# A change to a kernel

A Trainium2 kernel in Tile. Each change is traced through the code before it is run; then its result is given, and at the end why.

## The reference

~~~python
import math
import jax, jax.numpy as jnp
from jax import lax
import numpy as np
D_MODEL = 1024
BATCH = 1
SEQ = 256
DEPTH = 2
N_MIXERS = 2
N_SSD_LAYERS = (DEPTH + 1) // 2
N_SC_LAYERS = DEPTH // 2
RMS_EPS = 1e-5
D_FF = 2816
SSD_EXPAND = 2
SSD_D_INNER = SSD_EXPAND * D_MODEL
SSD_HEAD_DIM = 64
SSD_N_HEADS = SSD_D_INNER // SSD_HEAD_DIM
SSD_N_GROUPS = 4
SSD_HEADS_PER_GROUP = SSD_N_HEADS // SSD_N_GROUPS
SSD_D_STATE = 128
SSD_CONV_W = 4
SSD_CHUNK = 128
SSD_CONV_DIM = SSD_D_INNER + 2 * SSD_N_GROUPS * SSD_D_STATE
SSD_IN_DIM = SSD_D_INNER + SSD_CONV_DIM + SSD_N_HEADS
SSD_DT_MIN = 1e-3
SSD_DT_MAX = 1e-1
SC_CONV_W = 3
kernel_name = "hybrid_ssd_shortconv_macaron"
def rmsnorm(x, w):
    xf = x.astype(jnp.float32)
    inv = lax.rsqrt(jnp.mean(xf * xf, axis=-1, keepdims=True) + RMS_EPS)
    return (xf * inv).astype(x.dtype) * w
def swiglu(h, w_gate, w_up, w_down):
    return (jax.nn.silu(h @ w_gate) * (h @ w_up)) @ w_down
def causal_dwconv(u, w):
    k_w = w.shape[0]
    s = u.shape[1]
    upad = jnp.pad(u, ((0, 0), (k_w - 1, 0), (0, 0)))
    out = upad[:, 0:s] * w[0]
    for k in range(1, k_w):
        out = out + upad[:, k:k + s] * w[k]
    return out
def causal_decay(a_cs):
    t = a_cs.shape[-1]
    seg = a_cs[..., :, None] - a_cs[..., None, :]
    mask = jnp.tril(jnp.ones((t, t), dtype=bool))
    return jnp.exp(jnp.where(mask, seg, -jnp.inf))
def ssd_chunked(x, dt, a, bm, cm):
    b, s = x.shape[0], x.shape[1]
    nc = s // SSD_CHUNK
    G, E, P, L = SSD_N_GROUPS, SSD_HEADS_PER_GROUP, SSD_HEAD_DIM, SSD_CHUNK
    x_dt = x.astype(jnp.float32) * dt[..., None]
    xc = x_dt.reshape(b, nc, L, G, E, P)
    ac = (dt * a).reshape(b, nc, L, G, E).transpose(0, 3, 4, 1, 2)
    bc = bm.astype(jnp.float32).reshape(b, nc, L, G, SSD_D_STATE)
    cc = cm.astype(jnp.float32).reshape(b, nc, L, G, SSD_D_STATE)
    a_cs = jnp.cumsum(ac, axis=-1)
    lmat = causal_decay(a_cs)
    cb = jnp.einsum("bclgn,bcsgn->bgcls", cc, bc)
    y_diag = jnp.einsum("bgcls,bgecls,bcsgep->bclgep", cb, lmat, xc)
    decay_states = jnp.exp(a_cs[..., -1:] - a_cs)
    states = jnp.einsum("bclgn,bgecl,bclgep->bcgepn", bc, decay_states, xc)
    states = jnp.concatenate([jnp.zeros_like(states[:, :1]), states], axis=1)
    chunk_tot = jnp.pad(a_cs[..., -1], ((0, 0), (0, 0), (0, 0), (1, 0)))
    decay_chunk = causal_decay(jnp.cumsum(chunk_tot, axis=-1))
    new_states = jnp.einsum("bgezc,bcgepn->bzgepn", decay_chunk, states)
    prev_states = new_states[:, :-1]
    y_off = jnp.einsum("bclgn,bcgepn,bgecl->bclgep", cc, prev_states, jnp.exp(a_cs))
    return (y_diag + y_off).reshape(b, s, SSD_N_HEADS, P)
def ssd_mixer(h, w_in, conv_w, conv_b, dt_bias, a_log, d_skip, norm_w, w_out):
    b, s, _ = h.shape
    zxbcdt = h @ w_in
    z = zxbcdt[..., :SSD_D_INNER]
    xbc = zxbcdt[..., SSD_D_INNER:SSD_D_INNER + SSD_CONV_DIM]
    dt_raw = zxbcdt[..., SSD_D_INNER + SSD_CONV_DIM:]
    xbc = jax.nn.silu(causal_dwconv(xbc, conv_w) + conv_b)
    gn = SSD_N_GROUPS * SSD_D_STATE
    xs = xbc[..., :SSD_D_INNER].reshape(b, s, SSD_N_HEADS, SSD_HEAD_DIM)
    bm = xbc[..., SSD_D_INNER:SSD_D_INNER + gn].reshape(b, s, SSD_N_GROUPS, SSD_D_STATE)
    cm = xbc[..., SSD_D_INNER + gn:].reshape(b, s, SSD_N_GROUPS, SSD_D_STATE)
    dt = jax.nn.softplus(dt_raw.astype(jnp.float32) + dt_bias.astype(jnp.float32))
    a = -jnp.exp(a_log.astype(jnp.float32))
    y = ssd_chunked(xs, dt, a, bm, cm)
    y = y + xs.astype(jnp.float32) * d_skip.astype(jnp.float32)[:, None]
    y = y.reshape(b, s, SSD_D_INNER)
    g = y * jax.nn.silu(z.astype(jnp.float32))
    gg = g.reshape(b, s, SSD_N_GROUPS, SSD_D_INNER // SSD_N_GROUPS)
    gg = gg * lax.rsqrt(jnp.mean(gg * gg, axis=-1, keepdims=True) + RMS_EPS)
    g = gg.reshape(b, s, SSD_D_INNER).astype(h.dtype) * norm_w
    return g @ w_out
def shortconv_mixer(h, w_in, conv_w, w_out):
    bcu = h @ w_in
    bg = bcu[..., :D_MODEL]
    cg = bcu[..., D_MODEL:2 * D_MODEL]
    u = bcu[..., 2 * D_MODEL:]
    v = causal_dwconv(cg * u, conv_w)
    return (bg * v) @ w_out
def setup_inputs(seed: int = 0) -> dict:
    key = jax.random.key(seed)
    ks = jax.random.split(key, 20)
    f32 = jnp.float32
    nrm = lambda k, shape, fan_in: jax.random.normal(k, shape, f32) * (fan_in ** -0.5)
    x = jax.random.normal(ks[0], (BATCH, SEQ, D_MODEL), f32)
    norm_w = 1.0 + 0.01 * jax.random.normal(ks[1], (DEPTH, 3, D_MODEL), f32)
    ffn_w_gate = nrm(ks[2], (DEPTH, 2, D_MODEL, D_FF), D_MODEL)
    ffn_w_up = nrm(ks[3], (DEPTH, 2, D_MODEL, D_FF), D_MODEL)
    ffn_w_down = nrm(ks[4], (DEPTH, 2, D_FF, D_MODEL), D_FF)
    ssd_w_in = nrm(ks[5], (N_SSD_LAYERS, D_MODEL, SSD_IN_DIM), D_MODEL)
    ssd_conv_w = nrm(ks[6], (N_SSD_LAYERS, SSD_CONV_W, SSD_CONV_DIM), SSD_CONV_W)
    ssd_conv_b = 0.01 * jax.random.normal(ks[7], (N_SSD_LAYERS, SSD_CONV_DIM), f32)
    dt0 = jnp.exp(jax.random.uniform(ks[8], (N_SSD_LAYERS, SSD_N_HEADS), f32)
                  * (math.log(SSD_DT_MAX) - math.log(SSD_DT_MIN)) + math.log(SSD_DT_MIN))
    ssd_dt_bias = dt0 + jnp.log(-jnp.expm1(-dt0))
    ssd_a_log = jnp.log(jax.random.uniform(ks[9], (N_SSD_LAYERS, SSD_N_HEADS), f32, 1.0, 16.0))
    ssd_d = 1.0 + 0.1 * jax.random.normal(ks[10], (N_SSD_LAYERS, SSD_N_HEADS), f32)
    ssd_norm_w = 1.0 + 0.01 * jax.random.normal(ks[11], (N_SSD_LAYERS, SSD_D_INNER), f32)
    ssd_w_out = nrm(ks[12], (N_SSD_LAYERS, SSD_D_INNER, D_MODEL), SSD_D_INNER)
    sc_w_in = nrm(ks[13], (N_SC_LAYERS, D_MODEL, 3 * D_MODEL), D_MODEL)
    sc_conv_w = nrm(ks[14], (N_SC_LAYERS, SC_CONV_W, D_MODEL), SC_CONV_W)
    sc_w_out = nrm(ks[15], (N_SC_LAYERS, D_MODEL, D_MODEL), D_MODEL)
    final_norm_w = 1.0 + 0.01 * jax.random.normal(ks[16], (D_MODEL,), f32)
    return {"x": x, "norm_w": norm_w, "ffn_w_gate": ffn_w_gate, "ffn_w_up": ffn_w_up,
            "ffn_w_down": ffn_w_down, "ssd_w_in": ssd_w_in, "ssd_conv_w": ssd_conv_w,
            "ssd_conv_b": ssd_conv_b, "ssd_dt_bias": ssd_dt_bias, "ssd_a_log": ssd_a_log,
            "ssd_d": ssd_d, "ssd_norm_w": ssd_norm_w, "ssd_w_out": ssd_w_out,
            "sc_w_in": sc_w_in, "sc_conv_w": sc_conv_w, "sc_w_out": sc_w_out,
            "final_norm_w": final_norm_w}
def reference(x, norm_w, ffn_w_gate, ffn_w_up, ffn_w_down, ssd_w_in, ssd_conv_w, ssd_conv_b,
              ssd_dt_bias, ssd_a_log, ssd_d, ssd_norm_w, ssd_w_out, sc_w_in, sc_conv_w,
              sc_w_out, final_norm_w):
    for i in range(DEPTH):
        x = x + 0.5 * swiglu(rmsnorm(x, norm_w[i, 0]), ffn_w_gate[i, 0], ffn_w_up[i, 0], ffn_w_down[i, 0])
        h = rmsnorm(x, norm_w[i, 1])
        j = i // N_MIXERS
        if i % N_MIXERS == 0:
            mix = ssd_mixer(h, ssd_w_in[j], ssd_conv_w[j], ssd_conv_b[j], ssd_dt_bias[j],
                            ssd_a_log[j], ssd_d[j], ssd_norm_w[j], ssd_w_out[j])
        else:
            mix = shortconv_mixer(h, sc_w_in[j], sc_conv_w[j], sc_w_out[j])
        x = x + mix
        x = x + 0.5 * swiglu(rmsnorm(x, norm_w[i, 2]), ffn_w_gate[i, 1], ffn_w_up[i, 1], ffn_w_down[i, 1])
    return rmsnorm(x, final_norm_w)
_drawn_inputs = setup_inputs
def setup_inputs(seed=0):
    import zlib
    import numpy as np
    out = dict(_drawn_inputs(seed))
    spreads = {}
    factors = {'norm_w': 2.96,
     'ssd_conv_b': 4.222,
     'ssd_norm_w': 21.238,
     'final_norm_w': 32.724,
     'ssd_d': 8.0}
    for name, (base, spread) in spreads.items():
        noise = np.random.default_rng([zlib.crc32(name.encode()), seed]).standard_normal(out[name].shape)
        drawn = base * np.exp(spread * noise) if base else spread * noise
        out[name] = __import__('jax').numpy.asarray(drawn.astype(out[name].dtype))
    for name, factor in factors.items():
        out[name] = (out[name] * factor).astype(out[name].dtype)
    return out
~~~

## The kernel

This version passes the check below.

~~~python
from contextlib import ExitStack
import numpy as np
import concourse.bacc as bacc
import concourse.bass as bass
import concourse.tile as tile
from concourse import mybir
from concourse._compat import with_exitstack
from concourse.bass_utils import run_bass_kernel_spmd
F32 = mybir.dt.float32
F32R = mybir.dt.float32r
AF = mybir.ActivationFunctionType
ALU = mybir.AluOpType
P = 128
T = 256
D = 1024
DFF = 2816
KD = D // P
KF = DFF // P
NH = 32
DI = 2048
EPS = 1e-5
UNIT = 8 * P
C_NORM = 0
C_FINAL = C_NORM + 48
C_SSDN = C_FINAL + 8
C_CW = C_SSDN + 16
C_CB = C_CW + 96
C_SCW = C_CB + 24
C_DSK = C_SCW + 24
C_DTB = C_DSK + 16
C_ALOG = C_DTB + 32
C_ALL = C_ALOG + 32
def tile_order():
    o = []
    def col(a, c, ks, w=P):
        o.extend((a, k * P, c, w) for k in ks)
    def heads(cols, nk, last):
        for a, c in cols:
            col(a, c, range(nk - last))
        for a, c in cols:
            col(a, c, range(nk - last, nk))
    def ffn(i, j, first=False):
        g, u, d = f"gate{i}{j}", f"up{i}{j}", f"down{i}{j}"
        if first:
            for k in range(KD):
                col(g, 0, [k])
                col(u, 0, [k])
        else:
            heads([(g, 0), (u, 0)], KD, 2)
        for m in range(1, KF):
            col(g, m * P, range(KD))
            col(u, m * P, range(KD))
        heads([(d, 0), (d, P)], KF, 2)
        for m in range(2, KD):
            col(d, m * P, range(KF))
    ffn(0, 0, True)
    s = "ssd_in"
    b0, c0 = DI + DI, DI + DI + 512
    heads([(s, b0), (s, c0)], KD, 1)
    col(s, DI + 3072, range(KD), NH)
    for g in range(1, 4):
        col(s, b0 + g * P, range(KD))
        col(s, c0 + g * P, range(KD))
    for step in SSD_STEPS:
        kind, h = step[0], int(step[1])
        if kind in "xz":
            col(s, (DI if kind == "x" else 0) + (2 * h + int(step[2])) * P, range(KD))
        if kind == "o":
            for k, m in out_order(h, int(step[2])):
                col("ssd_out", m * P, [k])
    ffn(0, 1)
    ffn(1, 0)
    s = "sc_in"
    heads([(s, 0), (s, D), (s, 2 * D)], KD, 2)
    for m in range(1, KD):
        for b in range(3):
            col(s, b * D + m * P, range(KD))
    heads([("sc_out", 0), ("sc_out", P)], KD, 2)
    for m in range(2, KD):
        col("sc_out", m * P, range(KD))
    ffn(1, 1)
    return o
SSD_STEPS = (
    "d0 d1 x00 x01 z00 x10 x11 c0 z01 d2 x20 x21 t0 c1 x30 x31 z10 d3 x40 x41 t1 z11 x50 x51 c2 "
    "x60 x61 c3 x70 x71 "
    "e0 z20 u0 e1 z21 u1 y0 t2 z30 e2 z31 u2 y1 t3 z40 e3 z41 u3 n0 y2 t4 z50 r0 e4 z51 u4 y3 t5 "
    "o00 e5 o01 u5 n1 o02 y4 t6 z60 r1 e6 z61 u6 y5 o03 t7 z70 e7 z71 u7 n2 o10 y6 o11 r2 y7 o12 o13 "
    "n3 o20 o21 r3 o22 o23 o30 o31 o32 o33"
).split()
SILU_TILES = 4
RELU_HEADS = 2
def out_order(g, q):
    ks = range(4 * g, 4 * g + 4)
    if g < 3:
        return [(ks[q], m) for m in range(KD)]
    return [(k, m) for k in ks for m in (2 * q, 2 * q + 1)]
def units():
    us, cur, w, cap = [], [], 0, 2 * P
    for t in tile_order():
        if w + t[3] > cap:
            us.append(cur)
            cur, w = [], 0
            cap = 2 * P if len(us) < KD else UNIT
        cur.append(t)
        w += t[3]
    us.append(cur)
    return us
class Weights:
    LOOK = 2
    RAW = 5
    def __init__(self, nc, pool, flat, us):
        self.nc, self.pool, self.flat, self.us = nc, pool, flat, us
        self.raw, self.parts = {}, {}
        self.loaded = self.split_to = self.cur = self.idx = 0
        self.off = 0
    def load(self):
        u = self.loaded
        w = sum(t[3] for t in self.us[u])
        r = self.pool.tile([P, UNIT], F32, tag="raw", name=f"raw{u}", bufs=self.RAW)
        src = self.flat[self.off : self.off + P * w].rearrange("(p c) -> p c", p=P)
        self.nc.sync.dma_start(r[:, :w], src)
        self.off += P * w
        self.raw[u] = (r, w)
        self.loaded += 1
    def split(self):
        u = self.split_to
        while self.loaded <= min(u + self.RAW - 1, len(self.us) - 1):
            self.load()
        r, w = self.raw.pop(u)
        hi = self.pool.tile([P, UNIT], F32R, tag="whi", name=f"whi{u}", bufs=self.LOOK + 2)
        lo = self.pool.tile([P, UNIT], F32R, tag="wlo", name=f"wlo{u}", bufs=self.LOOK + 2)
        self.nc.scalar.copy(hi[:, :w], r[:, :w])
        self.nc.vector.tensor_sub(lo[:, :w], r[:, :w], hi[:, :w].bitcast(F32))
        self.parts[u] = (hi, lo)
        self.split_to += 1
    def next(self, a, r0, c0):
        if self.idx == len(self.us[self.cur]):
            self.parts.pop(self.cur)
            self.cur += 1
            self.idx = 0
        while self.split_to <= min(self.cur + self.LOOK, len(self.us) - 1):
            self.split()
        u = self.us[self.cur]
        t = u[self.idx]
        assert t[:3] == (a, r0, c0), (t, a, r0, c0)
        o = sum(x[3] for x in u[: self.idx])
        self.idx += 1
        hi, lo = self.parts[self.cur]
        return hi[:, o : o + t[3]], lo[:, o : o + t[3]]
@with_exitstack
def trunk(ctx: ExitStack, tc: tile.TileContext, xT, flat, par, cst, out):
    nc = tc.nc
    vec, act, pe = nc.vector, nc.scalar, nc.tensor
    const = ctx.enter_context(tc.tile_pool(name="const", bufs=1))
    wp = ctx.enter_context(tc.tile_pool(name="wp", bufs=2))
    big = ctx.enter_context(tc.tile_pool(name="big", bufs=1))
    tmp = ctx.enter_context(tc.tile_pool(name="tmp", bufs=2))
    psum = ctx.enter_context(tc.tile_pool(name="psum", bufs=1, space=bass.MemoryType.PSUM))
    dram = ctx.enter_context(tc.tile_pool(name="dram", bufs=1, space=bass.MemoryType.DRAM))
    W = Weights(nc, wp, flat, units())
    xa = const.tile([P, KD + KD * T], F32, tag="x", name="x")
    x = xa[:, KD:].rearrange("p (k t) -> p k t", k=KD)
    pr = const.tile([P, C_ALL], F32, tag="pr", name="pr")
    cs = const.tile([P, 3, P], F32, tag="cs", name="cs")
    meanD = const.tile([P, P], F32, tag="meanD", name="meanD")
    vec.memset(meanD, 1.0 / D)
    epst = const.tile([P, 1], F32, tag="eps", name="eps")
    vec.memset(epst, EPS)
    cuts = [0] + [KD + k * T for k in (1, 2, 4, 6, 8)]
    for a, b in zip(cuts, cuts[1:]):
        W.load()
        nc.sync.dma_start(xa[:, a:b], xT[:, a:b])
    nc.sync.dma_start(pr, par)
    nc.sync.dma_start(cs, cst)
    ident, tri, tris = cs[:, 0], cs[:, 1], cs[:, 2]
    ones = const.tile([P, 2], F32, tag="ones", name="ones")
    vec.memset(ones, 1.0)
    mhalf = const.tile([P, 2], F32, tag="mhalf", name="mhalf")
    vec.memset(mhalf, -0.5)
    def c(i):
        return pr[:, i : i + 1]
    n = [0]
    def nm(s):
        n[0] += 1
        return f"{s}_{n[0]}"
    def pair():
        return psum.tile([P, 2, 512], F32, tag="pp", name=nm("pp"), bufs=2)
    def single():
        return psum.tile([P, 512], F32, tag="ps", name=nm("ps"), bufs=4)
    def sb(tag, shape, bufs=2, dt=F32):
        return tmp.tile(shape, dt, tag=tag, name=nm(tag), bufs=bufs)
    def behind(i, first):
        if first is not None:
            tc.add_manual_dep(
                i.ins, first.ins.name,
                mybir.DependencyInfo(mybir.DependencyClass.NoSync, mybir.DependencyReason.DATA),
                reason="order",
            )
        return i
    def mm(ps, a, k, col, xs, first, last):
        hi, lo = W.next(a, k * P, col)
        if last:
            pe.matmul(ps[:, :T], lo, xs[:, 0], start=False, stop=False)
        pe.matmul(ps, hi, xs.rearrange("p a t -> p (a t)"), start=first, stop=last)
        if not last:
            pe.matmul(ps[:, :T], lo, xs[:, 0], start=False, stop=False)
    def mm3(ps, a, k, col, xs, first, last):
        hi, lo = W.next(a, k * P, col)
        pe.matmul(ps, hi, xs[:, 0], start=first, stop=False)
        pe.matmul(ps, hi, xs[:, 1], start=False, stop=False)
        trail.append(pe.matmul(ps, lo, xs[:, 0], start=False, stop=last))
    trail = []
    def run(f, tgts, nk, xs, last=0):
        cuts = ((0, nk - last), (nk - last, nk))
        if last == nk:
            cuts = [(k, k + 1) for k in range(nk)]
        for lo_k, hi_k in cuts:
            for ps, a, col in tgts:
                for k in range(lo_k, hi_k):
                    f(ps, a, k, col, xs[k], k == 0, k == nk - 1)
    def hilo(dst, src):
        act.copy(dst[:, 0], src)
        vec.tensor_sub(dst[:, 1], src, dst[:, 0].bitcast(F32))
    st = {}
    xt = []
    xw = big.tile([P, KD, T], F32, tag="xw", name="xw", bufs=1)
    def feed(m, widx, sq=True):
        xm = x[:, m]
        if widx is None:
            act.activation(xw[:, m], xm, AF.Copy, scale=c(C_FINAL + m))
        else:
            w = c(C_NORM + widx * 8 + m) if widx else xa[:, m : m + 1]
            t = big.tile([P, 2, T], F32R, tag="xhl", name=nm("xhl"), bufs=KD)
            act.activation(t[:, 0], xm, AF.Copy, scale=w)
            vec.scalar_tensor_tensor(
                t[:, 1], xm, w, t[:, 0].bitcast(F32), op0=ALU.mult, op1=ALU.subtract
            )
            st.setdefault("xhl", []).append(t)
        if sq:
            squares(m, last=widx is None and m == KD - 1)
    def squares(m, first=None, last=False):
        xm = x[:, m]
        if last:
            st["last"] = sb("sq", [P, T], 2)
            vec.tensor_mul(st["last"], xm, xm)
        elif m == 0:
            s = st["sq"] = sb("sqs", [P, T], 2)
            behind(act.activation(s, xm, AF.Square), first)
        else:
            q = sb("sq", [P, T], 2)
            behind(act.activation(q, xm, AF.Square), first)
            vec.tensor_add(st["sq"], st["sq"], q)
    def rms_inv(mean, sq):
        ps = single()
        pe.matmul(ps[:, :T], mean, sq, start=True, stop=True)
        r = sb("rt", [P, T], 1)
        act.activation(r, ps[:, :T], AF.Sqrt, bias=epst)
        v = sb("inv", [P, T], 2)
        vec.reciprocal(v, r)
        return v
    def tok_inv(scale, sq):
        ps = single()
        for b in range(2):
            pe.matmul(
                ps[:, 2 * b : 2 * b + 2], sq[:, b * P : (b + 1) * P], ones, start=True, stop=True
            )
        v = sb("tv", [P, 2], 2)
        act.activation(v, ps[:, 0:4:2], AF.Identity, bias=epst, scale=scale)
        nc.gpsimd.tensor_tensor(v, v, mhalf, op=ALU.pow)
        return v
    def spread(v):
        q = single()
        for b in range(2):
            pe.matmul(
                q[:, b * P : (b + 1) * P], v[:, b : b + 1].broadcast_to([P, P]), ident,
                start=True, stop=True,
            )
        return q[:, :T]
    def residual(m, ps, scale, widx):
        xm = x[:, m]
        t = sb("u4", [P, T], 2)
        vec.scalar_tensor_tensor(t, ps[:, T:], scale, xm, op0=ALU.mult, op1=ALU.add)
        vec.scalar_tensor_tensor(xm, ps[:, :T], scale, t, op0=ALU.mult, op1=ALU.add)
        feed(m, widx)
    def both(a):
        return a.unsqueeze(1).broadcast_to([P, 2, T])
    def split_act(t, sg, a, v):
        behind(act.copy(t[:, 0], sg), a)
        behind(vec.tensor_sub(t[:, 1], sg, t[:, 0].bitcast(F32)), v)
    def ffn(i, j, nxt):
        xs = st.pop("xhl")
        g, u, d = f"gate{i}{j}", f"up{i}{j}", f"down{i}{j}"
        acts = []
        inv = None
        done = None
        for m in range(KF):
            pp = pair()
            last = 0 if m else 2 if "sq" in st else KD
            run(mm, [(pp[:, 0], g, m * P), (pp[:, 1], u, m * P)], KD, xs, last)
            pb = sb("t2a", [P, 2, T], 2)
            s = sb("t2b", [P, 2, T], 3)
            first = act.copy(pb, pp[:, :, T:]), vec.tensor_add(s, pp[:, :, :T], pb)
            if done:
                split_act(*done, *first)
            if m == 0:
                if "sq" not in st:
                    for k in range(KD):
                        squares(k, first[0])
                inv = rms_inv(meanD, st.pop("sq"))
            vec.tensor_mul(s, s, both(inv))
            sg = sb("u3", [P, T], 2)
            silu = act.activation(sg, s[:, 0], AF.Silu)
            vec.tensor_mul(sg, sg, s[:, 1])
            t = big.tile([P, 2, T], F32R, tag="blk", name=nm("ac"), bufs=KF)
            acts.append(t)
            done = t, sg
        split_act(*done, None, None)
        if nxt is None:
            behind(act.activation(sb("rt", [P, T], 1)[:, :1], epst, AF.Sqrt), silu)
        project(d, KF, acts, 2, 0.5, nxt)
    def turn(m, first=None):
        for b in range(2):
            behind(
                pe.transpose(
                    xt[b][:, m // 4, m % 4 * P : (m % 4 + 1) * P], xw[:, m, b * P : (b + 1) * P], ident
                ),
                first,
            )
    def project(a, nk, ins, last, scale, nxt, head=2):
        if nxt is None:
            xt.extend([pair(), pair()])
        ps = [single() for _ in range(head)]
        run(mm, [(ps[m], a, m * P) for m in range(head)], nk, ins, last)
        for m in range(head):
            residual(m, ps[m], scale, nxt)
        for m in range(head, KD):
            p1 = single()
            run(mm, [(p1, a, m * P)], nk, ins)
            residual(m, p1, scale, nxt)
            if nxt is None:
                for k in [0, 1] if m == 3 else [m - 2] if m > 3 else []:
                    turn(k)
        if nxt is None:
            turn(KD - 2)
    def ssd(nxt):
        xs = st.pop("xhl")
        sq = st.pop("sq")
        ea = sb("ea", [P, NH], 1)
        tc.keep_in_program_order(act.activation(ea, pr[:, C_ALOG : C_ALOG + NH], AF.Exp))
        def conv_silu(dst, u, ct):
            a = sb("u2", [P, T], 3)
            def w(k):
                return c(C_CW + ct * 4 + k)
            act.activation(a, u, AF.Identity, bias=c(C_CB + ct), scale=w(3))
            for sh in (1, 2, 3):
                vec.scalar_tensor_tensor(
                    a[:, sh:], u[:, : T - sh], w(3 - sh), a[:, sh:], op0=ALU.mult, op1=ALU.add
                )
            silu(dst, a)
        exps, silus = [], []
        def silu(dst, src):
            silus.append(behind(act.activation(dst, src, AF.Silu), exps[0] if exps else None))
        b0, c0 = 2 * DI, 2 * DI + 512
        bT = [sb(f"bT{g}", [P, T], 1) for g in range(4)]
        cT = [sb(f"cT{g}", [P, T], 1) for g in range(4)]
        cbm = [sb(f"cbm{g}", [P, 2, P], 1) for g in range(4)]
        bk = [sb(f"bk{g}", [P, P], 1) for g in range(4)]
        raw = [None] * 4
        def bc(g):
            pp = pair()
            run(
                mm3,
                [(pp[:, 0, :T], "ssd_in", b0 + g * P), (pp[:, 1, :T], "ssd_in", c0 + g * P)],
                KD, xs, 1 if g == 0 else 0,
            )
            return pp
        def bc_norm(g, pp):
            raw[g] = sb("bc", [P, 2, T], 3)
            vec.tensor_mul(raw[g], pp[:, :, :T], both(inv))
        def bc_conv(g):
            conv_silu(bT[g], raw[g][:, 0], 16 + g)
            conv_silu(cT[g], raw[g][:, 1], 20 + g)
        def renorm(m):
            f = sb("u1", [P, T], 3)
            vec.tensor_mul(f, x[:, m], inv)
            w = c(C_NORM + 8 + m)
            t = big.tile([P, 2, T], F32R, tag="blk", name=nm("xn"), bufs=KF)
            act.activation(t[:, 0], f, AF.Copy, scale=w)
            vec.scalar_tensor_tensor(
                t[:, 1], f, w, t[:, 0].bitcast(F32), op0=ALU.mult, op1=ALU.subtract
            )
            return t
        def dt_path():
            pt = single()
            for b in range(2):
                pe.transpose(pt[:, b * NH : (b + 1) * NH], db[:NH, b * P : (b + 1) * P], ident[:NH, :NH])
            v, e, s, z, q, dt = (sb(f"dt{k}", [P, 2, NH], 1) for k in range(6))
            vec.tensor_add(
                v,
                pt[:, : 2 * NH].rearrange("p (b h) -> p b h", b=2),
                pr[:, C_DTB : C_DTB + NH].unsqueeze(1).broadcast_to([P, 2, NH]),
            )
            vec.scalar_tensor_tensor(e, v, -1.0, v, op0=ALU.mult, op1=ALU.max)
            act.activation(e, e, AF.Exp, scale=-1.0)
            vec.tensor_scalar_add(s, e, 2.0)
            vec.reciprocal(s, s)
            vec.tensor_mul(s, e, s)
            vec.tensor_mul(z, s, s)
            vec.tensor_scalar_mul(q, z, 1.0 / 15)
            for k in (13, 11, 9, 7, 5, 3):
                vec.scalar_tensor_tensor(q, q, 1.0 / k, z, op0=ALU.add, op1=ALU.mult)
            vec.scalar_tensor_tensor(q, q, 1.0, s, op0=ALU.add, op1=ALU.mult)
            vec.tensor_scalar_max(v, v, 0.0)
            vec.scalar_tensor_tensor(dt, q, 2.0, v, op0=ALU.mult, op1=ALU.add)
            ac = sb("ac", [P, 2, NH], 1)
            vec.scalar_tensor_tensor(
                ac, dt, -1.0, ea.unsqueeze(1).broadcast_to([P, 2, NH]), op0=ALU.mult, op1=ALU.mult
            )
            return dt, ac
        def decay_path(dt, ac, first):
            pa = single()
            behind(
                pe.matmul(
                    pa[:, : 2 * NH], tri, ac.rearrange("p b h -> p (b h)"), start=True, stop=True
                ),
                first,
            )
            pe.matmul(pa[:, 2 * NH : 3 * NH], tris, ac[:, 0], start=True, stop=True)
            pc = single()
            for b in range(2):
                pe.matmul(pc[:NH, b * P : (b + 1) * P], ac[:, b], tri, start=True, stop=True)
            at = sb("at", [P, T], 1)
            act.copy(at[:NH], pc[:NH, :T])
            ad = dram.tile([NH, T], F32, tag="ad", name="ad")
            nc.scalar.dma_start(ad, at[:NH])
            acs = sb("acs", [P, 2, NH], 1)
            vec.tensor_copy(acs, pa[:, : 2 * NH].rearrange("p (b h) -> p b h", b=2))
            dd = sb("dd", [P, NH], 1)
            exps.append(act.activation(dd, pa[:, 2 * NH : 3 * NH], AF.Exp))
            vec.tensor_mul(dd, dd, dt[:, 0])
            return acs, dd, ad
        def cb_path(g):
            pcb = single()
            for ch in range(2):
                sl = slice(ch * P, (ch + 1) * P)
                pe.matmul(pcb[:, sl], bT[g][:, sl], cT[g][:, sl], start=True, stop=True)
            pe.transpose(pcb[:, T : T + P], bT[g][:, :P], ident)
            vec.tensor_mul(
                cbm[g],
                pcb[:, :T].rearrange("p (b t) -> p b t", b=2),
                tri.unsqueeze(1).broadcast_to([P, 2, P]),
            )
            act.copy(bk[g], pcb[:, T : T + P])
        pp = bc(0)
        inv = sb("inv", [P, T], 2)
        act.copy(inv, spread(tok_inv(1.0 / D, sq)))
        pdt = single()
        run(mm, [(pdt[:NH], "ssd_in", DI + 3072)], KD, xs)
        db = sb("db", [P, T], 1)
        act.copy(db[:NH], pdt[:NH, T:])
        vec.tensor_add(db[:NH], pdt[:NH, :T], db[:NH])
        vec.tensor_mul(db[:NH], db[:NH], inv[:NH])
        bc_norm(0, pp)
        pp = bc(1)
        xn = [renorm(m) for m in range(4)]
        bc_norm(1, pp)
        with tc.high_priority(offset=400):
            dt, ac = dt_path()
        pp = bc(2)
        xn += [renorm(m) for m in range(4, 8)]
        bc_norm(2, pp)
        pp = bc(3)
        with tc.high_priority(offset=400):
            acs, dd, ad = decay_path(dt, ac, trail[-1])
        bc_norm(3, pp)
        xh, zh, gp = {}, {}, {}
        xdt, xdec, mt, ce, acb, state = {}, {}, {}, {}, {}, {}
        outs = [None] * 16
        def bcast(h):
            a = acb[h] = sb("acb", [P, 4, T], 2)
            nc.scalar.dma_start(a, ad[4 * h : 4 * h + 4].partition_broadcast(P))
        def do_x(h, e):
            if e == 0:
                xh[h] = big.tile([P, 2, T], F32, tag="blk", name=nm("xs"), bufs=KF)
            ps = single()
            run(mm3, [(ps[:, :T], "ssd_in", DI + (2 * h + e) * P)], KD, xn)
            conv_silu(xh[h][:, e], ps[:, :T], 2 * h + e)
        def do_z(h, e):
            if e == 0:
                zh[h] = big.tile([P, 2, T], F32, tag="blk", name=nm("zs"), bufs=KF)
            ps = single()
            run(mm3, [(ps[:, :T], "ssd_in", (2 * h + e) * P)], KD, xn)
            z = zh[h][:, e]
            if 2 * h + e < SILU_TILES:
                silu(z, ps[:, :T])
            else:
                th = sb("u3", [P, T], 2)
                act.activation(th, ps[:, :T], AF.Tanh, scale=0.5)
                vec.scalar_tensor_tensor(z, th, 1.0, ps[:, :T], op0=ALU.add, op1=ALU.mult)
        def do_t(h):
            pt = single()
            for ch in range(2):
                for e in range(2):
                    pe.transpose(
                        pt[:, ch * T + e * P : ch * T + (e + 1) * P],
                        xh[h][:, e, ch * P : (ch + 1) * P],
                        ident,
                    )
            ptv = pt.rearrange("p (c h q) -> p c h q", c=2, h=4)
            hs = slice(4 * h, 4 * h + 4)
            a = xdt[h] = sb("t2a", [P, 2, 4, 64], 2)
            vec.tensor_mul(a, ptv, dt[:, :, hs].unsqueeze(3).broadcast_to([P, 2, 4, 64]))
            b = xdec[h] = sb("xdec", [P, 4, 64], 2)
            vec.tensor_mul(b, ptv[:, 0], dd[:, hs].unsqueeze(2).broadcast_to([P, 4, 64]))
        def do_e(h):
            g = h // 2
            a = acb[h]
            e = mt[h] = sb("mt", [P, 4, T], 2)
            for q in range(4):
                for ch in range(2):
                    sl = slice(ch * P, (ch + 1) * P)
                    hd = 4 * h + q
                    if q < RELU_HEADS:
                        act.activation(
                            e[:, q, sl], a[:, q, sl], AF.Relu, bias=acs[:, ch, hd : hd + 1], scale=-1.0
                        )
                    else:
                        vec.tensor_scalar(
                            e[:, q, sl], a[:, q, sl], acs[:, ch, hd : hd + 1], 0.0,
                            op0=ALU.subtract, op1=ALU.min,
                        )
            behind(act.activation(e[:, :RELU_HEADS], e[:, :RELU_HEADS], AF.Exp, scale=-1.0), silus[-1])
            behind(act.activation(e[:, RELU_HEADS:], e[:, RELU_HEADS:], AF.Exp), silus[-1])
            vec.tensor_mul(
                e, e, cbm[g].rearrange("p b t -> p (b t)").unsqueeze(1).broadcast_to([P, 4, T])
            )
            f = ce[h] = sb("t2b", [P, 4, P], 3)
            behind(act.activation(f, a[:, :, P:], AF.Exp), silus[-1])
            vec.tensor_mul(f, f, cT[g][:, P:].unsqueeze(1).broadcast_to([P, 4, P]))
            if h + 2 < 8:
                bcast(h + 2)
        def do_u(h):
            ps = single()
            pe.matmul(
                ps[:, :T], bk[h // 2], xdec[h].rearrange("p h q -> p (h q)"), start=True, stop=True
            )
            s = state[h] = sb("state", [P, T], 2)
            act.copy(s, ps[:, :T])
        def do_y(h):
            g = h // 2
            s = state[h]
            py = single()
            for ch in range(2):
                for e in range(2):
                    for b in range(2):
                        hd = 2 * e + b
                        o = py[64 * b : 64 * b + 64, e * T + ch * P : e * T + (ch + 1) * P]
                        pe.matmul(
                            o, xdt[h][:, ch, hd], mt[h][:, hd, ch * P : (ch + 1) * P],
                            start=True, stop=ch == 0,
                        )
                        if ch == 1:
                            pe.matmul(
                                o, s[:, hd * 64 : (hd + 1) * 64], ce[h][:, hd], start=False, stop=True
                            )
            for e in range(2):
                m = 2 * h + e
                y = sb("u4", [P, T], 2)
                vec.scalar_tensor_tensor(
                    y, xh[h][:, e], c(C_DSK + m), py[:, e * T : (e + 1) * T], op0=ALU.mult, op1=ALU.add
                )
                z = zh[h][:, e]
                if m < SILU_TILES:
                    vec.tensor_mul(z, y, z)
                else:
                    vec.scalar_tensor_tensor(z, y, 0.5, z, op0=ALU.mult, op1=ALU.mult)
                if m % 4 == 0:
                    gp[g] = sb("gsq", [P, T], 2)
                    act.activation(gp[g], z, AF.Square)
                else:
                    q = sb("sq", [P, T], 2)
                    act.activation(q, z, AF.Square)
                    nc.gpsimd.tensor_add(gp[g], gp[g], q)
        def group_norm(g):
            iv = spread(tinv[g])
            for m in range(4 * g, 4 * g + 4):
                z = zh[m // 2][:, m % 2]
                f = sb("u4", [P, T], 2)
                vec.scalar_tensor_tensor(f, z, c(C_SSDN + m), iv, op0=ALU.mult, op1=ALU.mult)
                if g < 2:
                    t = big.tile([P, 2, T], F32R, tag="xhl", name=nm("gn"), bufs=KD)
                else:
                    t = big.tile([P, 2, T], F32R, tag="blk", name=nm("gn"), bufs=KF)
                outs[m] = t
                hilo(t, f)
        tinv = {}
        def do_n(g):
            tinv[g] = tok_inv(1.0 / 512, gp[g])
        acc = []
        def do_o(g, q):
            if not acc:
                acc.extend([pair(), pair()])
            for k, m in out_order(g, q):
                hi, lo = W.next("ssd_out", k * P, m * P)
                o = acc[m // 4][:, m % 4 // 2, m % 2 * T : (m % 2 + 1) * T]
                xk = outs[k]
                pe.matmul(o, hi, xk[:, 0], start=k == 0 and m % 2 == 0, stop=False)
                pe.matmul(o, hi, xk[:, 1], start=False, stop=False)
                pe.matmul(o, lo, xk[:, 0], start=False, stop=k == 15 and m % 2 == 1)
                if k == 15 and m % 2 == 1:
                    for mm_ in (m - 1, m):
                        xm = x[:, mm_]
                        o = acc[m // 4][:, m % 4 // 2, mm_ % 2 * T : (mm_ % 2 + 1) * T]
                        vec.tensor_add(xm, o, xm)
                        feed(mm_, nxt)
        bcast(0)
        bcast(1)
        todo = {
            "x": do_x, "z": do_z, "t": do_t, "e": do_e, "u": do_u, "y": do_y, "n": do_n, "r": group_norm,
            "c": cb_path, "d": bc_conv, "o": do_o,
        }
        for step in SSD_STEPS:
            todo[step[0]](*map(int, step[1:]))
    def shortconv(nxt):
        xs = st.pop("xhl")
        sq = st.pop("sq")
        outs = []
        inv = inv2 = None
        for m in range(KD):
            ps = [single() for _ in range(3)]
            run(mm3, [(ps[b][:, :T], "sc_in", b * D + m * P) for b in range(3)], KD, xs, 2 if m == 0 else 0)
            if m == 0:
                inv = rms_inv(meanD, sq)
                inv2 = sb("inv2", [P, T], 1)
                vec.tensor_mul(inv2, inv, inv)
            q = sb("u1", [P, T], 3)
            act.copy(q, ps[1][:, :T])
            vec.tensor_mul(q, ps[2][:, :T], q)
            vec.tensor_mul(q, q, inv2)
            v = sb("u2", [P, T], 3)
            def w(k):
                return c(C_SCW + m * 3 + k)
            act.activation(v, q, AF.Copy, scale=w(2))
            for sh in (1, 2):
                vec.scalar_tensor_tensor(
                    v[:, sh:], q[:, : T - sh], w(2 - sh), v[:, sh:], op0=ALU.mult, op1=ALU.add
                )
            vec.tensor_mul(v, ps[0][:, :T], v)
            vec.tensor_mul(v, v, inv)
            t = big.tile([P, 2, T], F32R, tag="blk", name=nm("sv"), bufs=KF)
            hilo(t, v)
            outs.append(t)
        project("sc_out", KD, outs, 2, 1.0, nxt)
    act.activation(sb("tv", [P, 2], 2)[:, :1], epst, AF.Silu)
    ps = single()
    for _ in range(8):
        pe.matmul(ps[:, :P], meanD, meanD, start=True, stop=True)
    for m in range(KD):
        if m < 4:
            W.split()
        feed(m, 0, sq=False)
    ffn(0, 0, 1)
    ssd(2)
    ffn(0, 1, 3)
    ffn(1, 0, 4)
    shortconv(5)
    ffn(1, 1, None)
    parts = st.pop("sq"), st.pop("last")
    inv = sb("tv", [P, 2], 2)
    ps = [single(), single()]
    for i, sq in enumerate(parts):
        for b in range(2):
            summed = pe.matmul(
                ps[b][:, :2], sq[:, b * P : (b + 1) * P], ones, start=i == 0, stop=i == 1
            )
    turn(KD - 1, summed)
    for b in range(2):
        act.activation(inv[:, b : b + 1], ps[b][:, :1], AF.Sqrt, bias=epst, scale=1.0 / D)
        vec.reciprocal(inv[:, b : b + 1], inv[:, b : b + 1])
    for c0, c1 in ((0, 512), (512, D)):
        for b in range(2):
            src = xt[b][:, c0 // 512, c0 % 512 : c0 % 512 + c1 - c0]
            dst = big.tile([P, 512], F32, tag="blk", name=nm("out"), bufs=KF)[:, : c1 - c0]
            if b == 0:
                act.activation(dst, src, AF.Copy, scale=inv[:, b : b + 1])
            else:
                vec.tensor_scalar_mul(dst, src, inv[:, b : b + 1])
            nc.sync.dma_start(out[b * P : (b + 1) * P, c0:c1], dst)
def per_channel(a):
    a = np.asarray(a, np.float32)
    t = a.shape[-1] // P
    return a.reshape(-1, t, P).transpose(2, 0, 1)
def kernel(**inputs):
    z = {k: np.asarray(v) for k, v in inputs.items()}
    src = {"ssd_in": z["ssd_w_in"][0], "ssd_out": z["ssd_w_out"][0],
           "sc_in": z["sc_w_in"][0], "sc_out": z["sc_w_out"][0]}
    for i in range(2):
        for j in range(2):
            src[f"gate{i}{j}"] = z["ffn_w_gate"][i, j]
            src[f"up{i}{j}"] = z["ffn_w_up"][i, j]
            src[f"down{i}{j}"] = z["ffn_w_down"][i, j]
    us = units()
    flat = np.empty(sum(P * t[3] for u in us for t in u), np.float32)
    o = 0
    for u in us:
        w = sum(t[3] for t in u)
        blk = flat[o : o + P * w].reshape(P, w)
        cc = 0
        for a, r0, c0, wd in u:
            blk[:, cc : cc + wd] = src[a][r0 : r0 + P, c0 : c0 + wd]
            cc += wd
        o += P * w
    xT = z["x"][0].reshape(T, KD, P).transpose(2, 1, 0).reshape(P, KD * T)
    xT = np.concatenate([per_channel(z["norm_w"][0, 0]).reshape(P, KD), xT], axis=1)
    par = np.concatenate(
        [
            per_channel(z["norm_w"]).reshape(P, 48),
            per_channel(z["final_norm_w"]).reshape(P, 8),
            per_channel(z["ssd_norm_w"]).reshape(P, 16),
            per_channel(z["ssd_conv_w"]).transpose(0, 2, 1).reshape(P, 96),
            per_channel(z["ssd_conv_b"]).reshape(P, 24),
            per_channel(z["sc_conv_w"]).transpose(0, 2, 1).reshape(P, 24),
            per_channel(np.repeat(z["ssd_d"][0], 64)).reshape(P, 16),
            np.broadcast_to(z["ssd_dt_bias"], (P, NH)),
            np.broadcast_to(z["ssd_a_log"], (P, NH)),
        ],
        axis=1,
    )
    par = np.ascontiguousarray(par)
    i = np.arange(P)
    cst = np.stack(
        [i[:, None] == i[None], i[:, None] <= i[None], i[:, None] > i[None]], axis=1
    ).astype(np.float32)
    arrays = {"xT": xT, "flat": flat, "par": par, "cst": cst}
    nc = bacc.Bacc("TRN2", target_bir_lowering=False, num_devices=1)
    args = [
        nc.dram_tensor(k, a.shape, mybir.dt.from_np(a.dtype), kind="ExternalInput").ap()
        for k, a in arrays.items()
    ]
    out = nc.dram_tensor("out", (T, D), F32, kind="ExternalOutput").ap()
    with tile.TileContext(nc) as tc:
        trunk(tc, *args, out)
    r = run_bass_kernel_spmd(nc, [arrays], core_ids=[0])
    return np.asarray(r.results[0]["out"]).reshape(1, T, D)
~~~

## The check

Each version is built for the chip and then run in the instruction-level simulator with its race detector on. The run must end, and the outputs must be finite and agree with the reference within bounds. A version can fail by a data race, a semaphore race, a deadlock, NaN or inf, wrong values, a read of memory that it has not written, or a refusal by the build. The simulator fills memory that was never written with NaN and refuses most reads of bytes that still belong to an earlier tile. Tile gives a tile its slot at its first write; tiles of one tag take their slots in the order in which the code first writes them, while other ready work may be reordered; a deadlock over slots is found when the kernel is built. The race detector takes semaphore waits and drains, with what follows from them, as order. Queue order serves between TensorE's matmuls and transposes, except in the row-tile case below; on another engine it does not order a compute instruction's write after an earlier compute instruction's read, whatever the distance. It also counts as data races, when nothing orders them, two engines on one PSUM bank and 32-partition quadrant, reads included; two matmuls from different row tiles of one tiling mode into one bank and quadrant; and two Pool instructions in which different Q7 cores both read or both write the same 16 partitions, the cores being counted from each operand's start partition. A wait on an engine's compute instruction covers its earlier compute instructions. Most reads of SBUF or PSUM bytes last written under another tensor's name are refused, padding included.

## Change 1, to the kernel above

~~~diff
--- before.py
+++ after.py
@@ -380,9 +380,9 @@
         def bc_conv(g):
             conv_silu(bT[g], raw[g][:, 0], 16 + g)
             conv_silu(cT[g], raw[g][:, 1], 20 + g)
-        def renorm(m):
+        def renorm(m, first=None):
             f = sb("u1", [P, T], 3)
-            vec.tensor_mul(f, x[:, m], inv)
+            behind(vec.tensor_mul(f, x[:, m], inv), first)
             w = c(C_NORM + 8 + m)
             t = big.tile([P, 2, T], F32R, tag="blk", name=nm("xn"), bufs=KF)
             act.activation(t[:, 0], f, AF.Copy, scale=w)
@@ -404,18 +404,19 @@
             act.activation(e, e, AF.Exp, scale=-1.0)
             vec.tensor_scalar_add(s, e, 2.0)
             vec.reciprocal(s, s)
-            vec.tensor_mul(s, e, s)
-            vec.tensor_mul(z, s, s)
-            vec.tensor_scalar_mul(q, z, 1.0 / 15)
-            for k in (13, 11, 9, 7, 5, 3):
-                vec.scalar_tensor_tensor(q, q, 1.0 / k, z, op0=ALU.add, op1=ALU.mult)
-            vec.scalar_tensor_tensor(q, q, 1.0, s, op0=ALU.add, op1=ALU.mult)
-            vec.tensor_scalar_max(v, v, 0.0)
-            vec.scalar_tensor_tensor(dt, q, 2.0, v, op0=ALU.mult, op1=ALU.add)
+            pool = nc.gpsimd
+            pool.tensor_mul(s, e, s)
+            pool.tensor_mul(z, s, s)
+            pool.tensor_scalar(q, z, 1.0 / 15, 1.0 / 13, op0=ALU.mult, op1=ALU.add)
+            for k in (11, 9, 7, 5, 3, 1):
+                pool.tensor_mul(q, q, z)
+                pool.tensor_scalar_add(q, q, 1.0 / k)
+            pool.tensor_mul(q, q, s)
+            pool.tensor_scalar_mul(q, q, 2.0)
+            pool.tensor_scalar_max(v, v, 0.0)
+            pool.tensor_add(dt, q, v)
             ac = sb("ac", [P, 2, NH], 1)
-            vec.scalar_tensor_tensor(
-                ac, dt, -1.0, ea.unsqueeze(1).broadcast_to([P, 2, NH]), op0=ALU.mult, op1=ALU.mult
-            )
+            pool.tensor_mul(ac, dt, ea.unsqueeze(1).broadcast_to([P, 2, NH]))
             return dt, ac
         def decay_path(dt, ac, first):
             pa = single()
~~~

### Trace

1. Hunks in order.
 - `renorm` gains `first=None`, and its multiply into `f` (tag `u1`) is wrapped in `behind`.
 - In `dt_path`, the chain from `mul(s, e, s)` to `dt` moves from VectorE to GpSimd. `scalar_tensor_tensor` is broken into multiply and add steps; the chain's tiles are `dt0` to `dt5`, each [P, 2, 32].
 - `ac` (tag `ac`, bufs 1) becomes `pool.tensor_mul(ac, dt, ea...)` where it was `dt * -1.0 * ea`.
 - No PSUM tile, tag or slot count changes.

2. The `renorm` wrapper. Both callers, `[renorm(m) for m in range(4)]` and `range(4, 8)`, pass no `first`. `behind` tests `if first is not None` and returns the instruction unchanged. No edge is added, so this hunk has no effect.

3. Operands on GpSimd. The Trainium skill's PSUM page says GpSimd cannot access PSUM. Does any moved instruction read `pt`? The only reader of `pt` is `vec.tensor_add(v, pt[...], ...)`, which stays on VectorE. `s`, `e`, `z`, `q`, `v`, `dt`, `ac` come from `sb`, and `ea` is `sb("ea", ...)`. All are SBUF and float32. The operators are multiply, add and max, with a step-0 broadcast read of `ea`. The kernel already issues `nc.gpsimd.tensor_add` and a GpSimd `tensor_tensor`. The printed lines show nothing that the build must refuse. The local name `pool` hides nothing used inside `dt_path`.

4. Order between engines. `s` is written by `vec.reciprocal(s, s)`, and `e` by the ACT `Exp`. The first GpSimd multiply reads both. These are tile accesses, so Tile tracks the read after write and emits the semaphore wait. Later `vec.tensor_mul(dd, dd, dt[:, 0])` and the `do_t` multiply read a `dt` written by GpSimd, and the TensorE matmuls read `ac`; they are tracked in the same way.

5. Q7 cores. Could two consecutive GpSimd instructions touch one partition group through different cores? Every operand starts at partition 0 and spans 128, so core k serves 16k to 16k+15 in each instruction. In-place forms such as `tensor_mul(q, q, z)` keep each byte on one core. The group square accumulator `gp[g]` is also full width. No pair crosses cores.

6. Series arithmetic. The old code started q = z/15, then did (q + 1/13)·z down to (q + 1/3)·z, then (q + 1)·s. The new code starts q = z/15 + 1/13.
 - First trip, k=11: q·z + 1/11.
 - Middle trip, k=7: q·z + 1/7.
 - Last trip, k=1: q·z + 1.
 Then come `q*s`, `q*2`, and `dt = q + max(v, 0)`. Both give 2·s·(1 + z/3 + ... + z^7/15) + max(v, 0), where s = e/(e+2) and z = s². `v` is clamped after `e` was derived from it, as before. `dt` is the same to rounding.

7. The sign of `ac`. The reference has `a = -jnp.exp(a_log)`, so `dt * a` is negative. In the kernel, `ea` is `act.activation(ea, pr[:, C_ALOG : ...], AF.Exp)`, which is positive. The host packs `z["ssd_a_log"]` unnegated. The removed `-1.0` supplied the minus sign. Now `ac = dt * exp(a_log)` is positive. Does another line restore the sign? `tri` and `tris` are 0/1 masks from `cst` with no sign. `decay_path` copies `pc` to `at` and `pa` to `acs` without scaling. The diff has no hunk there, so the sign is lost.

8. Consequence in the consumers.
 - `dd = Exp(pa[:, 2*NH : 3*NH])` is exp of the sum of `ac` over later tokens of chunk 0. It was at most 1 and is now at least 1.
 - `act.activation(f, a[:, :, P:], AF.Exp)` in `do_e` becomes exp of the positive running sum of chunk 1.
 - For `mt`, head q=0 computes Relu(acs_s − a_t). For t ≥ s this is now zero, so exp gives 1 and the decay vanishes. For q=2, min(a_t − acs_s, 0) is likewise 0. These are finite but wrong.

9. Do the two unclamped exponentials stay finite? float32 overflows above an exponent of about 88.7. `norm_w` is scaled by 2.96, and `ssd_w_in` columns have unit norm on average, so `dt_raw` has a spread near 3. The bias is the inverse softplus of 0.001 to 0.1, about −6.9 to −2.25. Take a middle head: bias −4.6, spread 3. The mean of max(v, 0) is about 3·(0.124 − 1.53·0.063) ≈ 0.08, and the mean softplus about 0.1. With A = 8, the sum over 127 tokens is near 100, already above 88. A head with bias −2.25 has a mean dt near 0.5; at A = 12 the sum is near 760. A is uniform from 1 to 16 over 32 heads, so many heads exceed the limit. The Trainium skill's table-set page gives special results for ±∞ inputs and a high saturation cubic; it does not state Exp's value on large finite input. The float32 result of exp(760) is infinity.

10. Spread of that infinity. In `dd` it meets `vec.tensor_mul(dd, dd, dt[:, 0])`, then `xdec = ptv * dd`, giving infinities of both signs. `do_u` sums them on TensorE: +inf plus −inf is NaN in `state`. `do_y` multiplies `state` by `ce`, itself infinite. The group norm and `ssd_out` mix the heads, so chunk 1 of x becomes NaN and reaches the output. No clamp lies on this path.

11. Weighing. The GpSimd move closes on SBUF operands, tracked dependencies and matching cores. The lost minus sign is certain on every schedule. It makes decays wrong everywhere, and the unclamped `Exp` overflows for the stated input scale, so non-finite values should be met before any comparison of values. The forecast is infinity or NaN; finite wrong values are the lesser possibility, if the exponential saturated.

Verdict before the run: it produces NaN or inf (chance of passing: 2 in 100).

### Result

The version produced NaN or inf.

~~~text
NonfiniteError: dt.float32@ps_218_2387_set+64:[[512, 128], [1, 32]]_acted has 1461 nonfinite elements, 35.6689453125%
~~~

## Trying a fix

Steps 7 and 9 found it. The message's offset 64 and 128 by 32 pattern are `pa[:, 2 * NH : 3 * NH]`, the input of the `Exp` into `dd`; 1461 of its 4096 results are nonfinite. The repair negates `ac` before any reader, leaving `dt` positive.

~~~diff
--- before.py
+++ after.py
@@ -418,4 +418,5 @@
             ac = sb("ac", [P, 2, NH], 1)
             pool.tensor_mul(ac, dt, ea.unsqueeze(1).broadcast_to([P, 2, NH]))
+            pool.tensor_scalar_mul(ac, ac, -1.0)
             return dt, ac
         def decay_path(dt, ac, first):
~~~

With `ac` negative again, every exponent in `decay_path` and `do_e` is at most zero apart from rounding, and the decays match the reference. The added GpSimd instruction works in place on the whole [P, 2, 32] tile, so each Q7 core keeps its partitions, and Tile orders the TensorE readers after it. No tile or slot is added. What remains is a fault in the moved chain that the overflow hid; its arithmetic and operands show none. Chance of passing: 95 in 100.

The patched version passed the check.

The run confirms that the negated `ac` passes the whole check with the chain on GpSimd; the patched version was not run on a chip. The patch cures the fault and adds no order beyond the data's own. It costs one more GpSimd instruction and gives up no part of the change. Putting `-dt` into `ac` before the multiply by `ea` would serve too. No run tested the `renorm` hunk alone.

## Why change 1 failed

The rule that decides the case comes from the code and the reference: `ac` must be `-dt * exp(a_log)`, because the reference uses `a = -jnp.exp(...)`. Before the change the `-1.0` inside the `ac` instruction supplied the sign. A chip would be harmed too, because the sign error is arithmetic that every schedule computes; the exact value its Exp table returns there is not run.

The trace in hindsight. The forecast was right, by the right cause, and the patched version's pass bears it out. Steps 7, 8 and 9 decided it and hold in their conclusions. One figure in step 9 is low: for bias −4.6 and spread 3 the mean softplus is about 0.16, not 0.1 (the mean of max(v, 0), about 0.08, plus about 0.08 from log(1 + exp(−|v|))), so the sum at A = 8 is about 160, not near 100. That only strengthens the step's conclusion. Step 9 left open whether `Exp` saturates on large finite input; the result settles this for the simulator, and not for a chip. Its input spread was an estimate, not a count from data. The NaN in `state` and in the output, step 10, is not run, since the failing run stopped at the `dd` Exp.

To carry over. When a fused instruction is split or moved to another engine, check that every immediate, a sign such as `-1.0` included, survives in the new instructions or in an operand, and follow a lost sign to any unclamped `Exp`.
